# A change to a kernel

A Trainium2 kernel in Tile. Each change is traced through the code before it is run; then its result is given, and at the end why.

## The inputs

From the reference program:

~~~python
D_MODEL = 1024
BATCH = 1
SEQ = 512
DEPTH = 1
N_META = 16
SSM_WIDTH = 1024
SSM_GROUP = 16
SSM_GROUPS = SSM_WIDTH // SSM_GROUP
SSM_STATE = 64
DT_MIN = 1e-3
DT_MAX = 1e-1
HGRN_WIDTH = 1024
HGRN_HEAD_DIM = 128
HGRN_HEADS = HGRN_WIDTH // HGRN_HEAD_DIM
HGRN_CHUNK = 16
D_FF = 2816
CONV_WIDTH = 3
EPS = 1e-6
IN_COLS = SSM_WIDTH + 4 * HGRN_WIDTH + 2 * D_MODEL
GRID_W = 64
N_MEM = 256
HEAD_DIM = 64
NA_HEADS = 6
NA_WIDTH = NA_HEADS * HEAD_DIM
NA_WIN_ROWS = 8
NA_WIN_COLS = 16
RW_HEADS = 6
RW_WIDTH = RW_HEADS * HEAD_DIM
DECAY_LORA = 64
AAA_LORA = 64
GATE_LORA = 128
MEM_HEADS = 4
MEM_WIDTH = MEM_HEADS * HEAD_DIM
N_BRANCH = 3
N_EXPERTS = 16
EC_CAPACITY = 2
EXPERT_FF = 2 * D_MODEL
RMS_EPS = 1e-6
GN_EPS = 64e-5
IN_WIDTHS = (NA_WIDTH, NA_WIDTH, NA_WIDTH, RW_WIDTH, RW_WIDTH, RW_WIDTH, DECAY_LORA, AAA_LORA, GATE_LORA, MEM_WIDTH, D_MODEL, D_MODEL, D_MODEL)
D_IN = sum(IN_WIDTHS)
_drawn_inputs = setup_inputs
def setup_inputs(seed=0):
    out = dict(first_inputs(seed))
    for name, value in second_inputs(seed + 1).items():
        if name != "x":
            out[name + "_2"] = value
    return out
def setup_inputs(seed=0):
    import zlib
    import numpy as np
    out = dict(_drawn_inputs(seed))
    spreads = {}
    factors = {'ssm_lambda_re': 64.0,
     'ssm_b_re': 3.042,
     'ssm_b_im': 3.367,
     'ssm_c_re': 3.165,
     'ssm_c_im': 3.294,
     'hgrn_norm_g': 4.797,
     'ffn_norm_g': 2.764,
     'conv_b': 4.631,
     'norm_mix_g_2': 3.333,
     'norm_mem_g_2': 8.0,
     'na_rpb_2': 32.689,
     'rw_mu_w_2': 25.702,
     'rw_w2_2': 2.913,
     'rw_a0_2': 3.421,
     'rw_k_k_2': 55.52,
     'rw_k_a_2': 5.349,
     'rw_ln_g_2': 44.136,
     'rw_ln_b_2': 58.128,
     'norm_ffn_g_2': 11.905,
     'norm_final_g_2': 7.766}
    for name, (base, spread) in spreads.items():
        noise = np.random.default_rng([zlib.crc32(name.encode()), seed]).standard_normal(out[name].shape)
        drawn = base * np.exp(spread * noise) if base else spread * noise
        out[name] = jnp.asarray(drawn.astype(out[name].dtype))
    for name, factor in factors.items():
        out[name] = (out[name] * factor).astype(out[name].dtype)
    return out
~~~

## The kernel

This version passes the check below. Parts that the changes do not touch are left out, as marked.

~~~python
import math
from contextlib import ExitStack
import numpy as np
import concourse.bass as bass
import concourse.tile as tile
from concourse import mybir
F32 = mybir.dt.float32
F32R = mybir.dt.float32r
BF16 = mybir.dt.bfloat16
I32 = mybir.dt.int32
AF = mybir.ActivationFunctionType
ALU = mybir.AluOpType
# ... lines 13 to 15 left out
D = 1024
L1 = 528
LT = 516
EPS = 1e-6
# ... lines 20 to 29 left out
        k.acc = self.g.enter_context(tc.tile_pool(name="a" + self.name, bufs=self.na, space=PSUM))
# ... lines 31 to 33 left out
class Kern:
    def __init__(self, tc, ap, ctx):
# ... lines 36 to 41 left out
        self.wp = ctx.enter_context(tc.tile_pool(name="wp", bufs=1))
        self.dr = ctx.enter_context(tc.tile_pool(name="dr", bufs=1, space=DRAM))
    def phase(self, name, acc=2, ps=4):
        return _Phase(self, name, acc, ps)
    nt = ("hA", "hB", "hcum", "hqin", "hf", "hlf", "hsg")
    nw = 544
# ... lines 48 to 50 left out
    def B(self, shape, tag, dt=F32):
        return self.big.tile(shape, dt, tag=tag, name=self.nm(tag))
    def T(self, shape, tag, dt=F32, bufs=1):
        return self.tp.tile(shape, dt, tag=tag, name=self.nm(tag), bufs=max(bufs, TWO.get(tag, 1)))
    def PS(self, shape, tag="ps"):
        return self.ps.tile(shape, F32, tag=tag, name=self.nm(tag))
    def ACC(self):
        return self.acc.tile([128, 2, 512], F32, tag="acc", name=self.nm("acc"))
    def ACC1(self):
        return self.acc.tile([128, 512], F32, tag="acc1", name=self.nm("acc1"))
    def run(self, *gens):
        st = [[0, n, g] for n, g in gens]
        while st:
            x = min(st, key=lambda x: x[0] / x[1])
            x[0] += 1
            if next(x[2], st) is st:
                st.remove(x)
# ... lines 68 to 70 left out
    def consts(self):
# ... lines 72 to 74 left out
        self.ones = self.B([128, 128], "ones")
        nc.gpsimd.memset(self.ones, 1.0 / D)
        self.pv = self.B([128, PV_W], "pv")
        nc.sync.dma_start(self.pv, self.ap["pv"])
    def pvc(self, name, i=0, n=1):
        o = PV[name][0] + i
        return self.pv[:, o:o + n]
    def split(self, hi, lo, src, eng=None):
        nc = self.nc
        nc.scalar.copy(hi, src)
        nc.vector.tensor_tensor(lo, src, hi.bitcast(F32), ALU.subtract)
    def load_w(self, src, nk):
        nc = self.nc
        out = []
        sv = src.rearrange("(k p) m -> p k m", p=128)
        for a in range(0, nk, 4):
            n = min(4, nk - a)
            raw = self.wp.tile([128, 4, 128], F32, tag="wraw", name=self.nm("wraw"), bufs=4)
            nc.sync.dma_start(raw[:, :n], sv[:, a:a + n])
            hi = self.wp.tile([128, 4, 128], F32R, tag="whi", name=self.nm("whi"), bufs=3)
            nc.scalar.copy(hi[:, :n], raw[:, :n])
            lo = self.wp.tile([128, 4, 128], F32R, tag="wlo", name=self.nm("wlo"), bufs=3)
            nc.vector.tensor_tensor(lo[:, :n], raw[:, :n], hi[:, :n].bitcast(F32), ALU.subtract)
            out += [(hi[:, k], lo[:, k]) for k in range(n)]
        return out
    def mm3(self, out, w, z, nk, sl, k0=0, first=True, last=True):
        nc = self.nc
        zh, zl = z
        for k in range(nk):
            wh, wl = w[k]
            for i, (a, b) in enumerate(((wh, zh), (wh, zl), (wl, zh))):
                nc.tensor.matmul(
                    out, a, b[:, k0 + k, sl],
                    start=(first and k == 0 and i == 0),
                    stop=(last and k == nk - 1 and i == 2),
                )
    def dense(self, src, z, off=0, width=264):
        w = self.load_w(src, 8)
        acc = self.ACC()
# ... lines 114 to 139 stand in the diff
        oi = out.bitcast(I32)
        v.tensor_scalar(ti, x.bitcast(I32), 1, None, ALU.logical_shift_right)
        v.tensor_scalar(oi, ti, -1, 0x5F3759DF, ALU.mult, ALU.add)
        for _ in range(3):
# ... lines 144 to 170 stand in the diff
        e.tensor_tensor(t2, xi, ai, ALU.mult)
        e.tensor_tensor(ore, t1, t2, ALU.subtract)
        e.tensor_tensor(t1, xr, ai, ALU.mult)
        e.tensor_tensor(t2, xi, ar, ALU.mult)
        e.tensor_tensor(oim, t1, t2, ALU.add)
    def s5_params(self):
# ... lines 177 to 184 left out
        S = self.T([128, 1024], "G")[:, 0:768].rearrange("p (a b) -> p a b", a=24)
        ix = [0]
        def t():
            ix[0] += 1
            return S[:, ix[0] - 1]
# ... lines 190 to 206 left out
        nc.scalar.activation(sh, r, AF.Sin, scale=0.5)
# ... lines 208 to 213 left out
        t1, t2 = t(), t()
# ... lines 215 to 217 left out
        self.cmul(*self.a2, *self.a1, *self.a1, t1, t2, v)
        self.cmul(*self.a4, *self.a2, *self.a2, t1, t2, v)
        self.cmul(*a8, *self.a4, *self.a4, t1, t2, v)
# ... lines 221 to 228 left out
        v.tensor_tensor(t2, li, li, ALU.mult)
        v.tensor_tensor(den, t1, t2, ALU.add)
# ... lines 231 to 242 left out
        for i, (r_, i_) in enumerate((self.a1, self.a2, self.a4, (cr, ci))):
            v.tensor_copy(P[:, i, 0], bc(r_.unsqueeze(1), [128, 2, 32]))
# ... lines 245 to 247 left out
    def lag_table(self, o, x, a, ps_, conj):
        v = self.nc.vector
        n = o.shape[3]
        ar, ai = (bc(w[:, :, ps_].unsqueeze(3), [128, 2, 8, n]) for w in a)
# ... lines 252 to 255 left out
    def tabs(self):
        self.t5 = self.B([128, 2, 2048], "A5")
        t6 = self.B([128, 4096], "A6")
# ... lines 259 to 264 left out
    def s5_states(self, qt):
        nc = self.nc
        v = nc.vector
        if qt == 0:
            self.G = self.T([128, 1024], "G")
# ... lines 270 to 292 left out
        for pr in range(8):
            for hf in range(2):
                for ri in range(2):
                    nc.tensor.matmul(
                        pg[64 * hf:64 * hf + 64, pr], (Er, Ei)[ri][:, pr, 4 * hf:4 * hf + 4].rearrange("p t h -> p (t h)"),
                        self.cblk[:, ri, 8 * qt + pr], start=(ri == 0), stop=(ri == 1))
        nc.scalar.copy(self.G[:, 256 * qt:256 * qt + 256], pg.rearrange("p a b -> p (a b)"))
        if qt == 3:
            dd = Er.rearrange("p a t h -> p (a t h)")
            nc.sync.dma_start(dd[96:128], self.ap["sdd"])
            v.tensor_tensor(self.G[96:128], self.G[96:128], dd[96:128], ALU.add)
# ... lines 304 to 320 stand in the diff
            (nc.scalar if t % 2 else nc.gpsimd).dma_start(self.U8[16 * t:16 * t + 16], udv[t])
    def s5_inputs(self, qt, ET):
        nc = self.nc
        if qt == 0:
            self.SV = self.B([128, 66, 2, 32], "A3")
            nc.vector.memset(self.SV[:, 0], 0.0)
        SV = self.SV
        for q in range(2 * qt, 2 * qt + 2):
            pt = self.ACC()
# ... lines 330 to 341 left out
    def s5_scan(self):
        v = self.nc.vector
        SV = self.SV
        for c in range(65):
            t1 = self.T([128, 2, 32], "sct1", bufs=2)
            t2 = self.T([128, 2, 32], "sct2", bufs=2)
            v.tensor_tensor(t1, SV[:, c], self.a8r, ALU.mult)
            v.tensor_tensor(t2, SV[:, c, ::-1], self.a8i, ALU.mult)
            v.tensor_tensor(t1, t1, SV[:, c + 1], ALU.add)
            v.tensor_tensor(SV[:, c + 1], t1, t2, ALU.add)
# ... lines 352 to 361 left out
    def s5_out(self, qt, y):
# ... lines 363 to 373 left out
        for t in range(8):
            (nc.scalar if t % 2 else nc.gpsimd).dma_start(
                Kt[0:16 * t + 16, t], self.G[112 - 16 * t:128, 256 * qt:256 * qt + 256])
        Fr, Fi = self.Er, self.Ei
        E = self.E
        a1, a2, a4, _ = self.apair
# ... lines 380 to 394 left out
        for q in range(2):
            pts = [self.PS([128, 4, 128]), self.PS([128, 4, 128])]
            for i in range(8):
                gl = 8 * q + i
                gg = 16 * qt + gl
# ... lines 400 to 407 left out
        for jj in range(2):
            j = 2 * qt + jj
            for th in range(2):
# ... lines 411 to 413 left out
                sq = self.T([128, 4, 66], "gsq", bufs=1)
# ... lines 415 to 470 left out
    def hgrn_head(self, h, z, yb, alt=None):
# ... lines 472 to 474 left out
        def T(tag, shape=(128, 17, 32), dt=F32, bufs=1):
            if alt is not None and tag in alt:
                n = 1
                for d in shape[1:]:
                    n *= d
                x = alt[tag][0:shape[0], 0:n]
                if len(shape) == 3:
                    x = x.rearrange("p (a b) -> p a b", a=shape[1])
                return x
            return self.T(list(shape), tag, dt, bufs)
# ... lines 485 to 491 left out
        nc.scalar.activation(fb, accf, AF.Tanh, scale=0.5)
# ... lines 493 to 502 left out
        nc.scalar.activation(sg, accg, AF.Tanh, scale=0.5)
# ... lines 504 to 517 left out
        nc.scalar.activation(flat(Bm), flat(lf), AF.Exp, scale=-1.0)
# ... lines 519 to 562 left out
        S = T("hS", (128, 128), bufs=3)
        nc.scalar.copy(S, om[:, 1])
        o = self.PS([128, 4, 128])
        for b in range(4):
# ... lines 567 to 569 left out
            for j in range(4):
# ... lines 571 to 575 left out
                v.scalar_tensor_tensor(S2, S, sm[:, 2, c:c + 1], wps[:, j], ALU.mult, ALU.add)
                S = S2
            yield
        ss = T("hss", (128, 5))
        junk = T("hjunk", (128, 128))
        for b in range(4):
            nc.scalar.activation(junk, o[:, b], AF.Square, accum_out=ss[:, b:b + 1])
        nc.gpsimd.memset(ss[:, 4:5], 1.0)
        nc.scalar.activation(junk[0:32], om[0:32, 0], AF.Square, accum_out=ss[0:32, 4:5])
        v.tensor_scalar(ss, ss, 1.0 / 128, None, ALU.mult)
# ... lines 586 to 588 left out
        v.tensor_scalar(rt, ss, EPS, None, ALU.add)
        self.rsqrt_small(rs, rt, rt2)
        on = T("hon", (128, 5, 128))
        v.tensor_tensor(on[:, 0:4], o, bc(rs[:, 0:4].unsqueeze(2), [128, 4, 128]), ALU.mult)
# ... lines 593 to 601 left out
    def first_rest(self, z, y, yb):
        nc = self.nc
        v = nc.vector
        w = LT // 2
        t0 = L1 - LT
        A = self.ap
        yh = self.B([128, 8, L1], "A2", F32R)
        yl = self.B([128, 8, L1], "A3", F32R)
        for k in range(8):
            self.split(yh[:, k, t0:], yl[:, k, t0:], y[:, k, t0:])
        ah = self.B([128, 8, L1], "A5", F32R)
        al = self.B([128, 8, L1], "A6", F32R)
        for j in range(8):
            acc = self.dense(A["ssm_w_glu"][:, 128 * j:128 * j + 128], (yh, yl), t0, w)
            t = self.T([128, 2, w], ("hf", "hlf")[j % 2])
            nc.scalar.activation(t, acc, AF.Tanh, scale=0.25)
            tf = t.rearrange("p n w -> p (n w)")
            v.scalar_tensor_tensor(tf, tf, 1.0, y[:, j, t0:], ALU.add, ALU.mult)
            self.split(ah[:, j, t0:], al[:, j, t0:], tf)
        bh = self.B([128, 8, L1], "A2", F32R)
        bl = self.B([128, 8, L1], "A3", F32R)
        for k in range(8):
            self.split(bh[:, k, t0:], bl[:, k, t0:], yb[:, k, t0:])
        mh = self.B([128, 8, L1], "A1", F32R)
        ml = self.B([128, 8, L1], "A4", F32R)
        for j in range(8):
            c = slice(128 * j, 128 * j + 128)
            ts = []
            for i, (src, x) in enumerate(((A["w_ssm_proj"], (ah, al)), (A["w_hgrn_proj"], (bh, bl)))):
                acc = self.dense(A["w_in"][:, 5120 + 1024 * i + 128 * j:5248 + 1024 * i + 128 * j], z, t0, w)
                t = self.T([128, 2, w], (("hf", "hlf"), ("hA", "hB"))[i][j % 2])
                nc.scalar.activation(t, acc, AF.Tanh, scale=0.5)
                acc = self.dense(src[:, c], x, t0, w)
                v.scalar_tensor_tensor(t, t, 1.0, acc, ALU.add, ALU.mult)
                ts.append(t.rearrange("p n w -> p (n w)"))
            v.tensor_tensor(ts[0], ts[0], ts[1], ALU.add)
# ... lines 638 to 650 stand in the diff
        def up(g):
            a, b = groups[g]
            hi = self.B([128, 8, 512], slots[g][0], F32R)
            lo = self.B([128, 8, 512], slots[g][1], F32R)
            for j in range(a, b):
                cv = []
# ... lines 657 to 667 stand in the diff
                t = self.T([128, 512], ("hkot", "hon")[j % 2])
                nc.scalar.activation(t, cv[0], AF.Tanh, scale=0.5)
                v.scalar_tensor_tensor(t, t, 1.0, cv[0], ALU.add, ALU.mult)
# ... lines 671 to 677 stand in the diff
                wt = self.load_w(A["w_down"][128 * a:128 * b, 128 * j:128 * j + 128], n)
                acc = self.ACC()
# ... lines 680 to 694 stand in the diff
    def first_(self):
# ... lines 696 to 709 stand in the diff
        def s5():
            yield from self.seq(self.s5_states, 4)
            yield from self.s5_scan()
            box.append(self.B([128, 8, L1], "A1"))
            yield from self.seq(lambda q: self.s5_out(q, box[0]), 4)
        nh = 6
        al = self.B([128, 8 * L1], "A1")
        alt = {t: al[:, 544 * i:544 * i + 544] for i, t in enumerate(("hf", "hlf", "hcum", "hA", "hB", "hqin", "hsg"))}
        self.run((13 * nh, self.seq(lambda h: head(h, alt if h in (1, 3) else None), nh)), (106, s5()))
        y = box[0]
        alt = self.hgrn_alt()
        for hd in range(nh, 8):
            self.run((1, head(hd, alt if (hd - nh) % 2 == 0 else None)))
        return self.first_rest(z, y, yb)
    def dense2(self, srcs, z, evac, nk=8):
        for i, src in enumerate(srcs):
            w = self.load_w(src, nk)
            acc = self.ACC1()
            self.mm3(acc, w, z, nk, slice(0, 512))
            evac(i, acc)
    def softmax_rows(self, s, ssum, n):
# ... lines 731 to 733 left out
        for i in range(n):
            nc.scalar.activation(s[:, i], s[:, i], AF.Exp, bias=m[:, i:i + 1], accum_out=ssum[:, i:i + 1])
    def attn_tail(self, s, n, vt, out):
        nc = self.nc
        pt = self.PS([128, n, 2, 128])
        for i in range(n):
            for hf in range(2):
                nc.tensor.transpose(pt[:, i, hf], s[:, i, 128 * hf:128 * hf + 128], self.ident)
        P = self.T([128, n, 2, 128], "attP", bufs=2)
        nc.scalar.copy(P, pt)
        for i in range(n):
            for hf in range(2):
                nc.tensor.matmul(out(i), P[:, i, hf], vt(i, hf), start=(hf == 0), stop=(hf == 1))
    def na(self, z, yh, yl):
# ... lines 748 to 753 left out
        off = (0, 8, 8, 16)
        for pr in range(3):
            t = {}
            def ev(i, acc):
# ... lines 758 to 761 left out
                if i == 0:
                    nc.scalar.activation(xv, av[:, ::-1, ::-1], AF.Copy, scale=0.125)
# ... lines 764 to 768 left out
            for b in range(2):
                p = self.PS([128, 2, 2, 128])
                for j in range(2):
                    c = cb[2 * b + j]
                    for hf in range(2):
                        nc.tensor.transpose(p[:, j, hf], vv[:, 8 * c + 128 * hf:8 * c + 128 * hf + 128], self.ident)
# ... lines 775 to 777 left out
            for hh in range(2):
# ... lines 779 to 781 left out
                src = self.ap["rpb"][h]
                nc.gpsimd.dma_start(bt, bass.AP(tensor=src.tensor, offset=src.offset, ap=[[720, 16], [48, 8], [1, 384]]))
                bm = self.T([128, 4, 32, 8], "nabm")
                for b in range(4):
                    nc.gpsimd.tensor_tensor(
                        bm[:, b], bt[:, :, off[b]:off[b] + 32].rearrange("p i c -> p c i"),
                        bc(mask[:, b].unsqueeze(2), [128, 32, 8]), ALU.add)
                for bp in range(2):
# ... lines 790 to 799 left out
                    self.attn_tail(
                        s, 2, lambda i, hf: vt[:, 2 * bp + i, hf, p0:p0 + 64],
# ... lines 802 to 804 left out
            v.tensor_tensor(ot, o, bc(ssum.rearrange("p h b -> p b h").unsqueeze(3), [128, 4, 2, 64]), ALU.mult)
            p = self.PS([128, 4, 128])
            for b in range(4):
                nc.tensor.transpose(p[:, b], ot[:, b].rearrange("p h d -> p (h d)"), self.ident)
            pv = p.rearrange("p b (w r) -> p (b w) r", r=8)[:, ::-1, ::-1]
            hi = yh[:, pr].rearrange("p (r w) -> p w r", r=8)
# ... lines 811 to 824 stand in the diff
        acc = self.ACC1().rearrange("p (j t) -> p j t", j=2)
        for j in range(2):
            w = self.load_w(W[:, 128 * j:128 * j + 128], 8)
            self.mm3(acc[:, j], w, (zh, zl), 8, slice(0, 256))
        nc.scalar.copy(self.mk, acc)
        acc = self.ACC1().rearrange("p (j t) -> p j t", j=2)
        for j in range(2):
            w = self.load_w(W[:, 256 + 128 * j:384 + 128 * j], 8)
            for b in range(2):
                n = 0
                for k, (wh, wl) in enumerate(w):
                    for a, c in ((zh, wh), (zh, wl), (zl, wh)):
                        nc.tensor.matmul(
                            acc[:, b, 128 * j:128 * j + 128], a[:, k, 128 * b:128 * b + 128], c,
                            start=(n == 0), stop=(n == 23))
                        n += 1
        nc.scalar.copy(self.mv, acc)
    def mem_attn(self, z, yh, yl):
# ... lines 843 to 845 left out
        def ev(i, acc):
            x = self.T([128, 512], ("naq", "nak")[i])
            nc.scalar.activation(x, acc, AF.Copy, scale=0.125)
            qs.append(x)
        self.dense2([self.ap["w_in_2"][:, 2560 + 128 * i:2688 + 128 * i] for i in range(2)], z, ev)
        for pr in range(2):
            o = self.PS([128, 4, 2, 64])
            ssum = self.T([128, 2, 4], "nass", bufs=2)
            for hh in range(2):
                p0 = 64 * hh
                for bp in range(2):
# ... lines 857 to 865 left out
                    for i in range(2):
                        nc.scalar.activation(s[:, i], p[:, i], AF.Exp, bias=m[:, i:i + 1], accum_out=ssum[:, hh, 2 * bp + i:2 * bp + i + 1])
                    self.attn_tail(
                        s, 2, lambda i, hf: self.mv[:, hf, 128 * pr + p0:128 * pr + p0 + 64],
# ... lines 870 to 872 left out
            v.tensor_tensor(ot, o, bc(ssum.rearrange("p h b -> p b h").unsqueeze(3), [128, 4, 2, 64]), ALU.mult)
# ... lines 874 to 876 left out
            self.split(yh[:, pr], yl[:, pr], p.rearrange("p b t -> p (b t)"))
    def rw_setup(self, z):
# ... lines 879 to 898 left out
        self.bd = self.T([128, 128], "rwbd")
        nc.sync.dma_start(self.bd, self.ap["bd64"])
# ... lines 901 to 907 stand in the diff
        lat = [self.T([128, 512], "x0", bufs=2), self.T([128, 512], "x0", bufs=2)]
        def ev(i, acc):
# ... lines 910 to 921 left out
        for n in ("A3", "A4"):
# ... lines 923 to 925 left out
        zt = self.T([128, 520], "x2")
        nc.gpsimd.memset(zt, 0.0)
        self.rwdm = []
        for i in range(2):
            m = self.dr.tile([66560], F32, name=self.nm("rwdm"))
            ds = [self.dr.tile([66560], F32, name=self.nm("rwdd")) for _ in range(2)]
# ... lines 932 to 934 left out
    def rw_mix(self, pr, z):
# ... lines 936 to 938 left out
        out = self.rwmixed
# ... lines 940 to 950 left out
        for i in range(3):
            c = 1152 + 384 * i + 128 * pr
            self.dense2([W[:, c:c + 128]], z, lambda _, acc: ev(i, acc))
            yield
    def rw_front(self, h):
        r, k, vch = (self.rwmixed[h, i] for i in range(3))
# ... lines 957 to 963 left out
        sq = self.T([128, 512], "x2")
        nc.scalar.activation(sq, kk, AF.Square)
        pn = self.PS([128, 4, 2])
        for b in range(4):
            nc.tensor.matmul(pn[:, b], sq[:, 128 * b:128 * b + 128], self.bd[:, 0:128:64], start=True, stop=True)
# ... lines 969 to 986 left out
        nc.scalar.activation(ld, pw, AF.Tanh, scale=0.5, bias=self.wa0[:, 0, h:h + 1])
        av = self.T([128, 512], "x3")
        nc.scalar.activation(av, pa, AF.Tanh, scale=0.5, bias=self.wa0[:, 1, h:h + 1])
# ... lines 990 to 1088 left out
        self.rwst[h] = (pc, A, IT, Bm)
# ... lines 1090 to 1093 left out
    def rw_back(self, h):
# ... lines 1095 to 1106 left out
        tmp = self.T([64, 15 * 15], "rwb2")
# ... lines 1108 to 1184 left out
    def rw_out(self, z, yh, yl):
# ... lines 1186 to 1191 left out
        def ev(i, acc):
            nc.scalar.activation(sg, acc, AF.Tanh, scale=0.5)
# ... lines 1194 to 1199 left out
        sq = self.rwA.rearrange("p b c t -> p (b c t)")[:, 0:1536].rearrange("p (a v) -> p a v", v=64)
        v.tensor_reduce(mn, y, AX.X, ALU.add)
        v.tensor_scalar(mn, mn, 1.0 / 64, None, ALU.mult)
        v.tensor_tensor(y, y, bc(mn.unsqueeze(2), [128, 24, 64]), ALU.subtract)
        nc.scalar.activation(sq, y, AF.Square)
        v.tensor_reduce(vr, sq, AX.X, ALU.add)
        v.tensor_scalar(vr, vr, 1.0 / 64, 64e-5, ALU.mult, ALU.add)
        self.rsqrt_small(rs, vr, t)
        v.tensor_tensor(y, y, bc(rs.unsqueeze(2), [128, 24, 64]), ALU.mult)
        for pr in range(3):
# ... lines 1210 to 1214 left out
            o = self.T([128, 512], ("x4", "x2")[pr % 2])
            v.tensor_scalar(o, p.rearrange("p a t -> p (a t)"), self.pvc("rw_ln_g", pr), self.pvc("rw_ln_b", pr), ALU.mult, ALU.add)
            v.tensor_tensor(o, o, self.bonus[:, pr], ALU.add)
            v.tensor_tensor(o, o, pg, ALU.mult)
            self.split(yh[:, pr], yl[:, pr], o)
    def merge_units(self, z, gate, wname, y, nk, tags, first):
        A = self.ap
        v = self.nc.vector
        def unit(j):
            c = slice(128 * j, 128 * j + 128)
            t = self.T([128, 512], tags[j % 2])
            def ev1(i, acc):
                self.nc.scalar.activation(t, acc, AF.Tanh, scale=0.5)
            def ev2(i, acc):
                v.scalar_tensor_tensor(t, t, 1.0, acc, ALU.add, ALU.mult)
                m = self.merged[:, j]
                if first:
                    self.nc.scalar.copy(m, t)
                else:
                    v.tensor_tensor(m, m, t, ALU.add)
# ... lines 1235 to 1264 stand in the diff
                        fill.pop(0)()
            self.rw_setup(z)
            self.rwmixed, self.rwst = {}, {}
            def run(*gens):
                gens = list(gens)
                while gens:
                    for x in list(gens):
                        if next(x, gens) is gens:
                            gens.remove(x)
            def filler(n):
                for _ in range(n):
                    if fill:
                        yield
                        yield
                        fill.pop(0)()
                yield
            def ahead(h):
# ... lines 1282 to 1293 stand in the diff
        mid.close()
        self.moe(xd)
    def tok_rstd(self, x, rs):
        nc = self.nc
        ss = self.T([128, 4], "mss")
        t = self.T([128, 4], "mst")
        for b in range(4):
            j = self.T([128, D], "mjunk")
            nc.scalar.activation(j, x[:, b], AF.Square, accum_out=ss[:, b:b + 1])
        nc.vector.tensor_scalar(ss, ss, 1.0 / D, EPS, ALU.mult, ALU.add)
        self.rsqrt_small(rs, ss, t)
    def moe(self, xd):
        nc = self.nc
# ... lines 1307 to 1313 stand in the diff
                v.tensor_tensor(ml[:, k], self.merged[:, k], mh[:, k].bitcast(F32), ALU.subtract)
            wr = self.T([128, 8, 16], "wr")
            nc.gpsimd.dma_start(wr, A["w_router_2"].rearrange("(k p) e -> p k e", p=128))
            v.tensor_tensor(wr, wr, bc(self.pvc("ffn_g2", 0, 8).unsqueeze(2), [128, 8, 16]), ALU.mult)
            gf = self.T([128, D], "gf")
            nc.gpsimd.dma_start(gf, bc(A["ffn_g2"], [128, D]))
            cst = self.T([128, 193], "moec")
# ... lines 1321 to 1327 stand in the diff
                v.scalar_tensor_tensor(xj, acc, 0.5, xr[j], ALU.mult, ALU.add)
                pt = self.PS([128, 4, 128])
                for b in range(4):
                    nc.tensor.transpose(pt[:, b], xj[:, 128 * b:128 * b + 128], self.ident)
                nc.scalar.copy(x2[:, :, 128 * j:128 * j + 128], pt)
                nc.tensor.matmul(lg, wr[:, j], xj, start=(j == 0), stop=(j == 7))
            xr = []
            for j in range(8):
                t = self.T([128, 512], "mye", bufs=2)
                nc.sync.dma_start(t, xd[128 * j:128 * j + 128])
                xr.append(t)
                self.dense2([A["w_out_2"][:, 128 * j:128 * j + 128]], (mh, ml), lambda i, acc: ev(j, acc))
            rs = self.T([128, 4], "mrs")
            self.tok_rstd(x2, rs)
# ... lines 1342 to 1349 left out
            v.tensor_tensor(af, pl, bc(rs.unsqueeze(2), s16), ALU.mult)
            v.tensor_reduce(sm, af, AX.X, ALU.max)
            v.tensor_tensor(af, af, bc(sm.unsqueeze(2), s16), ALU.subtract)
# ... lines 1353 to 1355 left out
            v.tensor_tensor(af, af, bc(sm.unsqueeze(2), s16), ALU.mult)
            a8 = self.T([128, 4, 8, 16], "ma8")
            v.tensor_copy(a8, bc(af.unsqueeze(2), [128, 4, 8, 16]))
# ... lines 1359 to 1369 left out
            hh = self.B([128, 4, D], "Z1", F32R)
            hl = self.B([128, 4, D], "Z2", F32R)
            for b in range(4):
# ... lines 1373 to 1379 stand in the diff
                oh = self.T([128, 4, 4, 64], "moh", F32R, bufs=2)
                v.tensor_tensor(
                    oh, bc(cst[:, 128:192].unsqueeze(1).unsqueeze(1), [128, 4, 4, 64]),
                    bc(st[:, :, 4 * g:4 * g + 4].unsqueeze(3), [128, 4, 4, 64]), ALU.is_equal)
                for dk in range(8):
                    if dk % 2 == 0:
                        p = self.PS([128, 2, 256])
                    for b in range(4):
                        for i, x in enumerate((hh, hl)):
# ... lines 1389 to 1391 left out
                    if dk % 2:
                        d = xe[dk // 4][:, dk % 4 - 1:dk % 4 + 1, 256 * g:256 * g + 256]
# ... lines 1394 to 1402 left out
            self.experts(xe, tv, slot, x2, cst)
            gn = self.T([128, D], "gf")
            nc.gpsimd.dma_start(gn, bc(A["final_g2"], [128, D]))
            self.tok_rstd(x2, rs)
            ov = A["out"].rearrange("(b p) d -> p b d", p=128)
            for b in range(4):
                v.scalar_tensor_tensor(x2[:, b], x2[:, b], rs[:, b:b + 1], gn, ALU.mult, ALU.mult)
                (nc.sync, nc.scalar)[b % 2].dma_start(ov[:, b], x2[:, b])
# ... lines 1411 to 1433 left out
        v.tensor_scalar(gt, a, t, 0.0, ALU.is_gt, ALU.add, accum_out=ng)
# ... lines 1435 to 1516 left out
def layout(I):
    I = {k: np.asarray(v) for k, v in I.items()}
# ... lines 1519 to 1601 left out
    for n in ("gate", "up", "down"):
# ... lines 1603 to 1609 left out
def kernel(**inputs):
    import concourse.bacc as bacc
    from concourse.bass_utils import run_bass_kernel_spmd
    nc = bacc.Bacc("TRN2", target_bir_lowering=False, num_devices=1)
    arrays = {n: np.ascontiguousarray(a) for n, a in layout(inputs).items()}
    ap = {n: nc.dram_tensor(n, a.shape, mybir.dt.from_np(a.dtype), kind="ExternalInput").ap() for n, a in arrays.items()}
# ... lines 1616 to 1621 stand in the diff
~~~

## The check

Each version is built for the chip and then run in the instruction-level simulator with its race detector on. The run must end, and the outputs must be finite and agree with the reference within bounds. A version can fail by a data race, a semaphore race, a deadlock, NaN or inf, wrong values, a read of memory that it has not written, or a refusal by the build. The simulator fills memory that was never written with NaN and refuses most reads of bytes that still belong to an earlier tile. Tile gives a tile its slot at its first write; tiles of one tag take their slots in the order in which the code first writes them, while other ready work may be reordered; a deadlock over slots is found when the kernel is built.

## Change 1, to the kernel above

~~~diff
--- before.py
+++ after.py
@@ -114,26 +114,29 @@
         for n in range(2):
             self.mm3(acc[:, n, :width], w, z, 8, slice(off + n * width, off + (n + 1) * width))
         return acc[:, :, :width]
-    def sumsq(self, srcs, n, w):
-        nc = self.nc
-        acc = self.ACC() if n == 2 else self.ACC1().unsqueeze(1)
-        nk = len(srcs)
-        for k, s in enumerate(srcs):
-            sq = self.T([128, self.nw], self.nt[k % 2])
-            nc.scalar.activation(sq[:, :n * w], s, AF.Square)
-            for i in range(n):
-                nc.tensor.matmul(acc[:, i, :w], self.ones, sq[:, i * w:(i + 1) * w], start=(k == 0), stop=(k == nk - 1))
-        return acc[:, :, :w]
-    def rsqrt(self, out, src, eps, tmp, t2):
+    def rsqrt(self, out, x, t2):
         nc = self.nc
         v = self.nc.vector
-        v.tensor_scalar(tmp, src, eps, None, ALU.add)
-        nc.scalar.activation(out, tmp, AF.Ln)
+        nc.scalar.activation(out, x, AF.Ln)
         nc.scalar.activation(out, out, AF.Exp, scale=-0.5)
         v.tensor_tensor(t2, out, out, ALU.mult)
-        v.tensor_tensor(t2, t2, tmp, ALU.mult)
+        v.tensor_tensor(t2, t2, x, ALU.mult)
         v.tensor_scalar(t2, t2, -0.5, 1.5, ALU.mult, ALU.add)
         v.tensor_tensor(out, out, t2, ALU.mult)
+    def scaled_split(self, x, g, hi, lo):
+        w = x.shape[-1]
+        t = self.T([128, self.nw], self.nt[2])
+        self.nc.vector.tensor_scalar(t[:, :w], x, g, None, ALU.mult)
+        self.split(hi, lo, t[:, :w])
+    def square_sum(self, S, x, k, scale=1.0):
+        nc = self.nc
+        w = x.shape[-1]
+        if k == 0:
+            nc.scalar.activation(S, x, AF.Square, scale=scale)
+        else:
+            sq = self.T([128, self.nw], self.nt[k % 2])
+            nc.scalar.activation(sq[:, :w], x, AF.Square, scale=scale)
+            nc.gpsimd.tensor_tensor(S, S, sq[:, :w], ALU.add)
     def rsqrt_small(self, out, x, t):
         v = self.nc.vector
         ti = t.bitcast(I32)
@@ -144,27 +147,6 @@
             v.tensor_tensor(t, out, out, ALU.mult)
             v.scalar_tensor_tensor(t, t, -0.5, x, ALU.mult, ALU.mult)
             v.scalar_tensor_tensor(out, t, 1.5, out, ALU.add, ALU.mult)
-    def rstd(self, srcs, n, w):
-        ms = self.sumsq(srcs, n, w)
-        r = self.T([128, n, w], self.nt[4])
-        tmp = self.T([128, n, w], self.nt[5])
-        t2 = self.T([128, n, w], self.nt[6])
-        self.rsqrt(r, ms, EPS, tmp, t2)
-        return r.rearrange("p n w -> p (n w)")
-    def norm_split(self, h, gname, off, n, w, hi, lo):
-        nc = self.nc
-        m = n * w
-        srcs = [h[:, k, off:off + m] for k in range(8)]
-        r = self.rstd(srcs, n, w)
-        for k in range(8):
-            z = self.T([128, self.nw], self.nt[2 + k % 2])
-            nc.vector.scalar_tensor_tensor(z[:, :m], srcs[k], self.pvc(gname, k), r, ALU.mult, ALU.mult)
-            self.split(hi[:, k, off:off + m], lo[:, k, off:off + m], z[:, :m])
-    def norm_plain(self, h, gname, off, n, w, out):
-        srcs = [h[:, k, off:off + n * w] for k in range(8)]
-        r = self.rstd(srcs, n, w)
-        for k in range(8):
-            self.nc.vector.scalar_tensor_tensor(out[:, k], srcs[k], self.pvc(gname, k), r, ALU.mult, ALU.mult)
     def cmul(self, ore, oim, xr, xi, ar, ai, t1, t2, eng):
         e = eng
         e.tensor_tensor(t1, xr, ar, ALU.mult)
@@ -304,17 +286,19 @@
         yield
         self.s5_inputs(qt, ET)
         yield
-    def s5_u(self, z):
+    def s5_u(self, z, r):
         nc = self.nc
         ud = self.dr.tile([1024, 8, 66], F32, name="ud")
         for j in range(8):
             acc = self.dense(self.ap["w_in"][:, 128 * j:128 * j + 128], z)
             u = self.T([128, 8, 66], "u", bufs=1)
             for n in range(2):
-                nc.scalar.copy(
+                nc.vector.tensor_tensor(
                     u[:, :, 33 * n:33 * n + 33].rearrange("p t c -> p c t"),
-                    acc[:, n].rearrange("p (c t) -> p c t", t=8))
+                    acc[:, n].rearrange("p (c t) -> p c t", t=8),
+                    r[:, 264 * n:264 * n + 264].rearrange("p (c t) -> p c t", t=8), ALU.mult)
             nc.scalar.dma_start(ud[128 * j:128 * j + 128], u)
+            yield
         self.U8 = self.B([128, 64, 66], "A2")
         udv = ud.rearrange("(g h) t c -> t h g c", h=16)
         for t in range(8):
@@ -638,13 +622,24 @@
             self.split(mh[:, j, t0:], ml[:, j, t0:], ts[0])
         h = self.B([128, 8, L1], "Z1")
         nc.sync.dma_start(h, A["hT"].rearrange("(k p) t -> p k t", p=128))
+        zh = self.B([128, 8, L1], "A5", F32R)
+        zl = self.B([128, 8, L1], "A6", F32R)
+        S = self.T([128, 1024], "VX0")[:, :LT]
         for j in range(8):
             acc = self.dense(A["w_out"][:, 128 * j:128 * j + 128], (mh, ml), t0, w)
-            hv = h[:, j, t0:].rearrange("p (n w) -> p n w", n=2)
+            hj = h[:, j, t0:]
+            hv = hj.rearrange("p (n w) -> p n w", n=2)
             v.scalar_tensor_tensor(hv, acc, 0.125, hv, ALU.mult, ALU.add)
-        zh = self.B([128, 8, L1], "A5", F32R)
-        zl = self.B([128, 8, L1], "A6", F32R)
-        self.norm_split(h, "ffn_g", t0, 2, w, zh, zl)
+            self.square_sum(S, hj, j)
+            self.scaled_split(hj, self.pvc("ffn_g", j), zh[:, j, t0:], zl[:, j, t0:])
+        ms = self.T([128, 544], self.nt[5])
+        r = self.T([128, 1024], "VX1")
+        for i in range(2):
+            ss = self.PS([128, w])
+            nc.tensor.matmul(ss, self.ones, S[:, w * i:w * i + w], start=True, stop=True)
+            v.tensor_scalar(ms[:, w * i:w * i + w], ss, EPS, None, ALU.add)
+        self.rsqrt(r[:, :LT], ms[:, :LT], self.T([128, 544], self.nt[6])[:, :LT])
+        rv = r[:, :LT].rearrange("p (n w) -> p n w", n=2)
         groups = ((0, 8), (8, 16), (16, 22))
         slots = (("A1", "A4"), ("A2", "A3"), ("A1", "A4"))
         parts = []
@@ -657,11 +652,11 @@
                 for i in range(2):
                     acc = self.dense(A["w_up"][:, 2816 * i + 128 * j:2816 * i + 128 * j + 128], (zh, zl), t0, w)
                     x = self.T([128, 2, w], (("hf", "hlf"), ("hA", "hB"))[i][j % 2])
-                    nc.scalar.copy(x, acc)
+                    v.tensor_tensor(x, acc, rv, ALU.mult)
                     xf = x.rearrange("p n w -> p (n w)")
                     c = self.T([128, 512], (("hcum", "hqin"), ("hsg", "hvv"))[i][j % 2])
                     m = 22 * i + j
-                    v.tensor_scalar(c, xf[:, 2:514], self.pvc("conv_w", m), self.pvc("conv_b", m), ALU.mult, ALU.add)
+                    nc.scalar.activation(c, xf[:, 2:514], AF.Identity, scale=self.pvc("conv_w", m), bias=self.pvc("conv_b", m))
                     v.scalar_tensor_tensor(c, xf[:, 3:515], self.pvc("conv_w", 44 + m), c, ALU.mult, ALU.add)
                     v.scalar_tensor_tensor(c, xf[:, 4:516], self.pvc("conv_w", 88 + m), c, ALU.mult, ALU.add)
                     cv.append(c)
@@ -671,7 +666,7 @@
                 v.tensor_tensor(t, t, cv[1], ALU.mult)
                 self.split(hi[:, j - a], lo[:, j - a], t)
             parts.append((hi, lo))
-        def down(g):
+        def down(g, done=None):
             a, b = groups[g]
             n = b - a
             for j in range(8):
@@ -680,15 +675,45 @@
                 self.mm3(acc[:, 0], wt, parts[g], n, slice(0, 512))
                 hv = h[:, j, 16:528]
                 v.scalar_tensor_tensor(hv, acc[:, 0], 0.5, hv, ALU.mult, ALU.add)
+                if done:
+                    done(j, hv)
         up(0)
         up(1)
         down(0)
         up(2)
         down(1)
-        down(2)
-        x = self.B([128, 8, 512], "Z2")
-        self.norm_plain(h, "final_g", 16, 2, 256, x)
-        return x
+        self.mem_norm()
+        SS = self.T([128, 1024], "VX0")
+        S = [SS[:, 0:512], SS[:, 512:1024]]
+        def sums(j, hj):
+            self.square_sum(S[0], hj, j)
+            self.square_sum(S[1], hj, j, self.pvc("final_g", j))
+        down(2, sums)
+        gg = self.T([128, 8], "lbm")
+        v.tensor_tensor(gg, self.pvc("final_g", 0, 8), self.pvc("mix_g2", 0, 8), ALU.mult)
+        ss = [self.PS([128, 512]), self.PS([128, 512])]
+        for i in range(2):
+            nc.tensor.matmul(ss[i], self.ones, S[i], start=True, stop=True)
+        T = lambda n: self.T([128, 544], n)[:, :512]
+        ms, t2, r1, r2 = T("hf"), T("hlf"), T("hcum"), T("hqin")
+        v.tensor_scalar(ms, ss[0], EPS, None, ALU.add)
+        self.rsqrt(r1, ms, t2)
+        v.tensor_tensor(ms, r1, r1, ALU.mult)
+        v.tensor_tensor(ms, ms, ss[1], ALU.mult)
+        v.tensor_scalar(ms, ms, EPS, None, ALU.add)
+        self.rsqrt(r2, ms, t2)
+        v.tensor_tensor(r2, r2, r1, ALU.mult)
+        zh = self.B([128, 8, 512], "A5", F32R)
+        zl = self.B([128, 8, 512], "Z2", F32R)
+        x = self.B([128, 8, 512], "A6")
+        for k in range(8):
+            hk = h[:, k, 16:528]
+            t = T(("hA", "hB")[k % 2])
+            v.scalar_tensor_tensor(t, hk, gg[:, k:k + 1], r2, ALU.mult, ALU.mult)
+            self.split(zh[:, k], zl[:, k], t)
+        for k in range(8):
+            v.scalar_tensor_tensor(x[:, k], h[:, k, 16:528], self.pvc("final_g", k), r1, ALU.mult, ALU.mult)
+        return x, (zh, zl)
     def first(self):
         with self.phase("tp1"):
             return self.first_()
@@ -696,14 +721,36 @@
         nc = self.nc
         self.consts()
         h = self.B([128, 8, L1], "A1")
-        nc.sync.dma_start(h, self.ap["hT"].rearrange("(k p) t -> p k t", p=128))
+        hv = self.ap["hT"].rearrange("(k p) t -> p k t", p=128)
+        for k in range(0, 8, 2):
+            (nc.sync, nc.scalar)[k // 2 % 2].dma_start(h[:, k:k + 2], hv[:, k:k + 2])
+        uh = self.B([128, 8, L1], "A5", F32R)
+        ul = self.B([128, 8, L1], "A6", F32R)
+        ss = [self.PS([128, 264]), self.PS([128, 264])]
+        for k in range(8):
+            self.scaled_split(h[:, k], self.pvc("mix_g", k), uh[:, k], ul[:, k])
+            sq = self.T([128, 544], self.nt[k % 2])
+            nc.scalar.activation(sq[:, :L1], h[:, k], AF.Square)
+            for i in range(2):
+                nc.tensor.matmul(ss[i], self.ones, sq[:, 264 * i:264 * i + 264], start=(k == 0), stop=(k == 7))
+        r = self.T([128, 640], "hon")
+        tmp = self.T([128, 544], self.nt[5])
+        t2 = self.T([128, 544], self.nt[6])
+        for i in range(2):
+            nc.vector.tensor_scalar(tmp[:, 264 * i:264 * i + 264], ss[i], EPS, None, ALU.add)
+        self.rsqrt(r[:, :L1], tmp[:, :L1], t2[:, :L1])
         zh = self.B([128, 8, L1], "Z1", F32R)
         zl = self.B([128, 8, L1], "Z2", F32R)
-        self.norm_split(h, "mix_g", 0, 2, 264, zh, zl)
         z = (zh, zl)
+        def normed():
+            for k in range(8):
+                t = self.T([128, 544], self.nt[2 + k % 2])
+                nc.vector.scalar_tensor_tensor(t[:, :L1], h[:, k], self.pvc("mix_g", k), r[:, :L1], ALU.mult, ALU.mult)
+                self.split(zh[:, k], zl[:, k], t[:, :L1])
+                yield
+        self.run((8, self.s5_u((uh, ul), r)), (8, normed()))
         self.s5_params()
         self.hgrn_prep()
-        self.s5_u(z)
         yb = self.B([128, 8, L1], "A4")
         head = lambda h, alt=None: self.hgrn_head(h, z, yb, alt)
         box = []
@@ -811,14 +858,28 @@
             lo = yl[:, pr].rearrange("p (r w) -> p w r", r=8)
             nc.scalar.copy(hi, pv)
             v.tensor_tensor(lo, pv, hi.bitcast(F32), ALU.subtract)
-    def mem_kv(self):
+    def mem_norm(self):
         nc = self.nc
         v = nc.vector
         m = self.B([128, 8, 256], "A2")
         nc.sync.dma_start(m, self.ap["memT"].rearrange("(k p) t -> p k t", p=128))
-        zh = self.B([128, 8, 256], "A3", F32R)
-        zl = self.B([128, 8, 256], "A4", F32R)
-        self.norm_split(m, "mem_g2", 0, 1, 256, zh, zl)
+        zz = self.B([128, 2, 8, 256], "A3", F32R)
+        self.memz = (zz[:, 0], zz[:, 1])
+        S = self.T([128, 1024], "G")[:, :256]
+        for k in range(8):
+            self.square_sum(S, m[:, k], k)
+        ss = self.PS([128, 256])
+        nc.tensor.matmul(ss, self.ones, S, start=True, stop=True)
+        ms, t2, r = (self.T([128, 544], n)[:, :256] for n in ("hf", "hlf", "hcum"))
+        v.tensor_scalar(ms, ss, EPS, None, ALU.add)
+        self.rsqrt(r, ms, t2)
+        for k in range(8):
+            t = self.T([128, 544], self.nt[2 + k % 2])[:, :256]
+            v.scalar_tensor_tensor(t, m[:, k], self.pvc("mem_g2", k), r, ALU.mult, ALU.mult)
+            self.split(zz[:, 0, k], zz[:, 1, k], t)
+    def mem_kv(self):
+        nc = self.nc
+        zh, zl = self.memz
         self.mk = self.T([128, 2, 256], "mk")
         self.mv = self.T([128, 2, 256], "mv")
         W = self.ap["w_mem_kv_2"]
@@ -901,7 +962,7 @@
         self.rwreset = self.T([128, 8, 64], "rwreset", BF16)
         nc.gpsimd.memset(self.rwreset, 1.0)
         nc.gpsimd.memset(self.rwreset[:, :, 0:1], 0.0)
-        sl = self.B([128, 4096], "A5")
+        sl = self.B([128, 4096], "A1")
         self.lm = [sl[:, 0:512], sl[:, 512:1024]]
         self.yacc = sl[:, 1024:2560].rearrange("p (a h v) -> p a h v", a=4, h=6)
         self.bonus = sl[:, 2560:4096].rearrange("p (a t) -> p a t", a=3)
@@ -1235,30 +1296,31 @@
             self.dense2([A["w_in_2"][:, gate + 128 * j:gate + 128 * j + 128]], z, ev1)
             self.dense2([A[wname][:, c]], y, ev2, nk)
         return [lambda j=j: unit(j) for j in range(8)]
-    def second(self, x):
+    def second(self, x, z):
         nc = self.nc
         mid = ExitStack()
         mp = mid.enter_context(self.tc.tile_pool(name="mid", bufs=1))
         self.nw = 512
         xd = self.dr.tile([1024, 512], F32, name="xd")
-        zh = self.B([128, 8, 512], "Z1", F32R)
-        zl = self.B([128, 8, 512], "A1", F32R)
-        z = (zh, zl)
-        a6r = self.B([128, 4096], "A6", F32R)
-        yh, yl = (a6r[:, 1536 * i:1536 * i + 1536].rearrange("p (k t) -> p k t", k=3) for i in range(2))
-        mem_h = a6r[:, 3072:4096].rearrange("p (k t) -> p k t", k=2)
+        nc.scalar.dma_start(xd.rearrange("(k p) t -> p k t", p=128), x)
         mem_l = mp.tile([128, 2, 512], F32R, tag="meml", name="meml")
         with self.phase("2a", 2, 6):
-            self.nt = ("n0", "n1", "n2", "n3", "n4", "n5", "n6")
-            nc.sync.dma_start(xd.rearrange("(k p) t -> p k t", p=128), x)
-            self.norm_split(x, "mix_g2", 0, 1, 512, zh, zl)
             self.mem_kv()
+            a6r = self.B([128, 4096], "A6", F32R)
+            yh, yl = (a6r[:, 1536 * i:1536 * i + 1536].rearrange("p (k t) -> p k t", k=3) for i in range(2))
+            mem_h = a6r[:, 3072:4096].rearrange("p (k t) -> p k t", k=2)
             self.na(z, yh, yl)
             self.mem_attn(z, mem_h, mem_l)
         with self.phase("2b", 2, 6):
-            self.merged = self.B([128, 8, 512], "Z2")
+            self.merged = self.B([128, 8, 512], "Z1")
             fill = self.merge_units(z, 2816, "w_branch_na_2", (yh, yl), 3, ("g0", "g0"), True)
             fill += self.merge_units(z, 4864, "w_branch_mem_2", (mem_h, mem_l), 2, ("g0", "g0"), False)
+            def filler(n):
+                for _ in range(n):
+                    if fill:
+                        fill.pop(0)()
+            self.rw_setup(z)
+            self.rwmixed, self.rwst = {}, {}
             def filler(n):
                 for _ in range(n):
                     if fill:
@@ -1282,12 +1344,12 @@
                 if h % 2 == 0:
                     yield from self.rw_mix(h // 2, z)
                 yield from self.rw_front(h)
-            run(ahead(0), filler(1))
+            self.run((1, ahead(0)), (1, filler(1)))
             for h in range(6):
-                run(self.rw_back(h), *([ahead(h + 1)] if h < 5 else []), filler(3))
+                self.run(*[(1, x) for x in (self.rw_back(h), *([ahead(h + 1)] if h < 5 else []), filler(3))])
             b6 = self.B([128, 4096], "A6", F32R)
             rh, rl = (b6[:, 1536 * i:1536 * i + 1536].rearrange("p (k t) -> p k t", k=3) for i in range(2))
-            run(filler(99))
+            self.run((1, filler(99)))
             self.rw_out(z, rh, rl)
             for u in self.merge_units(z, 3840, "w_branch_rw_2", (rh, rl), 3, ("g0", "g0"), False):
                 u()
@@ -1307,7 +1369,7 @@
         v = nc.vector
         A = self.ap
         with self.phase("2c", 2, 6):
-            mh = self.B([128, 8, 512], "A5", F32R)
+            mh = self.B([128, 8, 512], "A1", F32R)
             ml = self.B([128, 8, 512], "A4", F32R)
             for k in range(8):
                 nc.scalar.copy(mh[:, k], self.merged[:, k])
@@ -1321,7 +1383,7 @@
             nc.gpsimd.dma_start(cst, A["moec"])
             jb = self.T([128, 10], "moej", I32)
             nc.gpsimd.dma_start(jb, A["moej"])
-            x2 = self.B([128, 4, D], "A1")
+            x2 = self.B([128, 4, D], "A5")
             lg = self.PS([16, 512])
             def ev(j, acc):
                 xj = self.T([128, 512], "mact", bufs=2)
@@ -1373,7 +1435,7 @@
                 t = self.T([128, D], "mjunk")
                 v.scalar_tensor_tensor(t, x2[:, b], rs[:, b:b + 1], gf, ALU.mult, ALU.mult)
                 self.split(hh[:, b], hl[:, b], t)
-            xe = [self.B([128, 4, D], n) for n in ("A5", "A6")]
+            xe = [self.B([128, 4, D], n) for n in ("A1", "A6")]
             tv = self.T([128, 16], "mtv")
             ptv = self.ACC1()
             for g in range(4):
@@ -1616,6 +1678,6 @@
     ap["out"] = nc.dram_tensor("out", (512, D), F32, kind="ExternalOutput").ap()
     with tile.TileContext(nc) as tc, ExitStack() as ctx:
         k = Kern(tc, ap, ctx)
-        k.second(k.first())
+        k.second(*k.first())
     r = run_bass_kernel_spmd(nc, [arrays], core_ids=[0])
     return r.results[0]["out"].reshape(1, 512, D)
~~~

### Trace

1. The hunks in order.
   - `sumsq`, `rstd`, `norm_split` and `norm_plain` go; `rsqrt(out, x, t2)`, `scaled_split` and `square_sum` come, on tags `self.nt[0..2]`.
   - `s5_u` becomes a generator with a per-token `r`, and `acc*r` on the Vector engine.
   - `first_rest`: `zh`/`zl` (A5/A6) are written in the `w_out` loop; `S` in VX0, `r` in VX1, `rv` applied in `up`; the first conv tap moves to the Scalar engine.
   - `down` gets `done`; `mem_norm` runs before `down(2, sums)`; the final norm and the second norm are fused, with zh in A5, zl in Z2, x in A6.
   - `first_`: split loads, `uh`/`ul` in A5/A6, `r` in "hon", a `normed` generator.
   - `mem_kv` splits into `mem_norm` (A2, A3, G, hf, hlf, hcum, `nt[2+k%2]`) and the projections.
   - The rw slab moves A5 to A1; merged moves Z2 to Z1; mh, x2 and xe swap A1 and A5; `second(x, z)`; a second `filler`, `rw_setup` and reset of `rwmixed` are inserted.

2. `rsqrt`: `out` gets Ln(x), then Exp(-0.5·), then `t2 = out*out*x`, `1.5 - 0.5*t2`, and a multiply. `x` is kept intact, so it must already hold EPS. Every caller adds it: `tmp` in `first_`, `ms` in `first_rest` and in `mem_norm`. Values hold.

3. `first_`: two `PS([128, 264])` tiles accumulate over k=0..7, interleaved. A tile of 1056 bytes pads to one 2 KiB bank, so the two groups sit in different banks and each `start=(k == 0)` clears only its own bits, as the Trainium skill's PSUM page states for a zero region. `uh[:, k]` is 528 wide and the scratch `nw` is 544. `r[:, 264*n:264*n+264]` matches the 264 columns of `acc[:, n]`, split 33 by 8 on both sides. The add-on multiply has one PSUM input and one SBUF input, which is legal.

4. Does `self.run((8, s5_u), (8, normed()))` finish both? `next(x[2], st) is st` removes only an exhausted generator, and `st` empties only when both are done. The U8 loads after the last yield are therefore issued. `uh`/`ul` have their last reader there. "hon" holds 640 floats in `hgrn_head` as well, and `r` has no reader after this run. Closed.

5. `first_rest`: could writing A5 while the `w_out` loop runs wait on itself? Earlier A5/A6 tiles `ah`/`al` are last read in the loop that fills mh/ml; the `w_out` loop reads A1/A4 only. `S` in VX0: j=0 writes through the Scalar engine, j=1..7 add on GpSimd in SBUF; widths are 516. `w = 258`, so `rv` is [128, 2, 258], as `acc` is. `r` in VX1 lives until `up(2)`; no printed line between takes VX1. Whether the space for VX0 and VX1 existed is in lines left out.

6. The conv tap: `AF.Identity, scale=..., bias=...` with [128, 1] columns gives w*x+b, the same as the former mult-add. The Trainium skill's ScalarE page allows per-partition pointers for both. Closed.

7. `mem_norm` is reached after `down(1)`, still inside `phase("tp1")`. The printed `nt` is `("hA", "hB", "hcum", "hqin", "hf", "hlf", "hsg")`; the former renaming to n0..n6 stood in `second` and is removed. A2 and A3 held `parts[1]`, last read by `down(1)`. `zz` is 2*8*256 = 4096 floats, under the 4224 of the other A3 tiles. The sums: k=0 writes S in G, k=1..7 use hB, hA, and so on; one matmul, then `ms`, `t2`, `r` take "hf", "hlf", "hcum".

8. Now the loop of `mem_norm`: `t = self.T([128, 544], self.nt[2 + k % 2])`. At k=0 that is `nt[2]` = "hcum", the tag of `r`. The instruction is `v.scalar_tensor_tensor(t, m[:, k], ..., r, ...)`: it reads the old "hcum" tile and is the first write of a new one. How many slots has "hcum"? `T` gives `max(bufs, TWO.get(tag, 1))`, bufs=1 here; `TWO` is in lines left out.
   - With one slot, `t` for k=0 needs the slot of `r`. The release of `r` waits for all its readers: this instruction itself and those of k=1..7. The instruction waits on a release that waits on it, a cycle on every schedule.
   - With two slots, `r` keeps one and t(0), t(2), t(4), t(6) take the other in turn: no cycle.

9. Which count do printed lines indicate? `up` alternates `("hcum", "hqin")` by `j % 2`, and `("hf", "hlf")`, `("hA", "hB")` likewise; hand alternation serves single-slot tags. `first_` builds `alt` for exactly "hf", "hlf", "hcum", "hA", "hB", "hqin", "hsg" so that two heads overlap, which would be idle work if those had two slots. The removed `norm_split` kept `r` in `nt[4]` and `z` in `nt[2 + k % 2]`, so no collision existed there. One slot is strongly indicated, though not shown.

10. Does the fused tail repeat this? `ms, t2, r1, r2` take hf, hlf, hcum, hqin; the loop's `t` takes hA and hB. At k=0 the write goes to hA, whose last tile was a `sq` of `square_sum`, already consumed by the GpSimd add. No collision. `S[1]` sums (g·h)² / D after the ones matmul, times r1² is the mean square of x, so r2 and `gg*r2*r1` agree with the two norms.

11. `normed()` uses the same `nt[2 + k % 2]`, but its `r` is in "hon", and `scaled_split` uses `nt[2]` with no long-lived "hcum" tile. So the clash is confined to `mem_norm`.

12. `second`: the inserted block makes `self.rw_setup(z)` run twice, as the old call still follows the context lines. The second call rebinds `self.bd`, `sl` (A1), `rwdm` and the rest; the first call's tiles get no later reader through the rebound names, so they can release. The later generator `filler` overrides the two plain ones. Wasteful, not visibly wrong; lines 879 to 898 are left out. `self.run` with weights 1 exhausts each generator.

13. Slab moves: z stays in A5 and Z2 through `merge_units`; merged in Z1; `mh` in A1 follows `bonus`, last read in `rw_out`; x2 in A5 follows z; `hh` in Z1 follows the copy of merged; xe in A1 follows `mh`. x in A6 is read by the DMA to `xd` before `a6r` writes A6. No printed cycle or clobber.

14. Weighing: arithmetic, banks and shapes close; the double setup is harmless on the printed lines. The "hcum" clash is met first, at build, and on every schedule if the tag has one slot. The remaining doubt is the unseen `TWO`. The forecast is a slot deadlock found by the build in `mem_norm` at k=0.

Verdict before the run: it deadlocks (chance of passing: 17 in 100).

### Result

The version deadlocked.

~~~text
DeadlockException: Deadlock detected!
Tile hcum_1891_12488 (needed by I-12489, InstTensorScalarPtr from kernel.py::878) is waiting for a slot of tag 'hcum' of pool 'ttp1' (bufs=1); all of that tag's slots are held by hcum_1890_12480.
Tile whi_2001_12956 (needed by I-12957, InstTensorCopy from kernel.py::95) is waiting for a slot of tag 'whi' of pool 'wp' (bufs=3); all of that tag's slots are held by whi_1992_12914, whi_1995_12920, whi_1998_12950.
Tile wraw_2013_13052 (needed by I-13053, InstDMACopy from kernel.py::93) is waiting for a slot of tag 'wraw' of pool 'wp' (bufs=4); all of that tag's slots are held by wraw_2000_12954, wraw_2004_12986, wraw_2007_12992, wraw_2010_13046.
If the tiles on a line above must be live at the same time, raise bufs= for their tag or give some of them another tag.
  line 1679, in kernel: with tile.TileContext(nc) as tc, ExitStack() as ctx:
~~~

## Trying a fix

Steps 8 and 9 found this: with `bufs=1` now shown, hcum_1891_12488 is the first `t` in the `mem_norm` loop, and its holder hcum_1890_12480 is `r`. I-12489 reads the one and writes the other. A repair must keep `r` outside `nt[2]` and `nt[3]`; "hsg" is free there.

~~~diff
--- before.py
+++ after.py
@@ -871,5 +871,5 @@
         ss = self.PS([128, 256])
         nc.tensor.matmul(ss, self.ones, S, start=True, stop=True)
-        ms, t2, r = (self.T([128, 544], n)[:, :256] for n in ("hf", "hlf", "hcum"))
+        ms, t2, r = (self.T([128, 544], n)[:, :256] for n in ("hf", "hlf", "hsg"))
         v.tensor_scalar(ms, ss, EPS, None, ALU.add)
         self.rsqrt(r, ms, t2)
~~~

The loop writes only "hcum" and "hqin" while `r` sits in "hsg", whose last `up(2)` tile has all its readers earlier in the code. No tag and no space is added, since "hsg" already holds 544 floats. The `whi` and `wraw` waits are likely later weight loads stalled behind this cycle. The risk is a fault hidden so far, above all the doubled `rw_setup` and the moved slabs, whose printed lines show none. Chance of passing: 82 in 100.

The patched version passed the check.

The run confirms that "hsg" for `r` ends the cycle, a cure that gives up no part of the change; the patched version was not run on a chip. "A repair must keep `r` outside" is too strong: taking `t` off "hcum" would also do. "The loop writes only" is false, as its `split` also writes `zz`. The `whi` and `wraw` waits ended with this one change of tag, which bears out the guess that they were stalled behind the cycle.

## Why change 1 failed

A tile needs a free slot at its first write, and a slot is freed after all accessors of the tile in it. The rule comes from Tile's release scheme. On a one-slot tag, an instruction therefore cannot read the old tile and first-write the new one. In the kernel before change 1, `rstd` kept `r` in `nt[4]` while `norm_split` put `z` in `nt[2 + k % 2]`, so the two never shared a tag.

On a chip. The build stops while the instructions are being ordered, so no program exists and nothing reaches a chip.

The trace in hindsight. Step 8 decided it, and step 9 inferred the single slot from hand alternation, because `TWO` is left out; the message settles that. Step 2 holds: the printed lines call `rsqrt` five times in the three functions it names, three of them in `first_rest`, and EPS is added before each call. The duplicate `self.rw_setup(z)` of step 12 is also in the patched version, so it does not fail the check; its judgement had rested partly on left-out lines. In step 5, "reads A1/A4 only" is false, as the `w_out` loop also reads `h` in Z1, but that leaves A5 and A6 free as the step concludes. In step 7, the other A3 tiles are not all of 4224 floats: the `lo` of `parts[1]` has 4096.

To carry over. When a change merges or splits a helper that picks scratch tiles by computed tag, evaluate the tag for each trip and compare it with the tags of tiles still read in that loop. With more slots, the same cycle comes when every slot of the tag holds a tile that the first-writing instruction itself reads, or that has a remaining user which depends on that instruction.
